# A change to a kernel

A Trainium2 kernel in Tile for eight cores. Each change is traced through the code before it is run; then its result is given, and at the end why.

## The inputs

From the reference program:

~~~python
D_MODEL = 2048
BATCH = 1
SEQ = 256
DEPTH = 1
CHUNK = 64
EPS = 1e-6
M_HEADS = 8
M_HEAD_DIM = D_MODEL // M_HEADS
M_WIDTH = M_HEADS * M_HEAD_DIM
M_CONV = 4
A_HEADS = 8
A_QK_DIM = D_MODEL // (2 * A_HEADS * 2) * 2
A_V_DIM = 2 * A_QK_DIM
A_QK_WIDTH = A_HEADS * 2 * A_QK_DIM
A_WIDTH = A_HEADS * A_V_DIM
Q_BLOCK = 128
ALIBI_SLOPES = 2.0 ** (-8.0 * np.arange(1, A_HEADS + 1) / A_HEADS)
D_FF = 5632
FF_CONV = 3
IN_SIZES = (2 * M_WIDTH,
            M_WIDTH,
            M_WIDTH,
            2 * M_HEADS,
            A_QK_WIDTH,
            A_QK_WIDTH,
            A_WIDTH,
            2 * D_MODEL)
IN_TOTAL = int(sum(IN_SIZES))
IN_SPLITS = [int(s) for s in np.cumsum(IN_SIZES)[:-1]]
kernel_name = 'hybrid_mlstm_diffattn_convffn'
_drawn_inputs = setup_float32
def setup_float32(seed: int = 0) -> dict:
    key = jax.random.key(0)
    ks = jax.random.split(key, 24)
    f32 = jnp.float32
    def nrm(k, shape, scale):
        return jax.random.normal(k, shape, f32) * scale
    def gain(k, n):
        return 1.0 + nrm(k, (DEPTH, n), 0.02)
    b_i = nrm(ks[3], (DEPTH, M_HEADS), 0.1)
    b_f = jnp.linspace(3.0, 6.0, M_HEADS, dtype=f32)[None, :] + nrm(ks[4], (DEPTH, M_HEADS), 0.1)
    return {
        'x': nrm(ks[0], (BATCH, SEQ, D_MODEL), 1.0),
        'g_pre_mix': gain(ks[1], D_MODEL),
        'w_in': nrm(ks[2], (DEPTH, D_MODEL, IN_TOTAL), D_MODEL ** -0.5),
        'b_gates': jnp.concatenate([b_i, b_f], axis=-1),
        'm_conv_w': nrm(ks[5], (DEPTH, M_CONV, 2 * M_WIDTH), M_CONV ** -0.5),
        'm_conv_b': nrm(ks[6], (DEPTH, 2 * M_WIDTH), 0.02),
        'm_head_norm': gain(ks[7], M_WIDTH),
        'lambda_q1': nrm(ks[8], (DEPTH, A_QK_DIM), 0.1),
        'lambda_k1': nrm(ks[9], (DEPTH, A_QK_DIM), 0.1),
        'lambda_q2': nrm(ks[10], (DEPTH, A_QK_DIM), 0.1),
        'lambda_k2': nrm(ks[11], (DEPTH, A_QK_DIM), 0.1),
        'a_head_norm': gain(ks[12], A_WIDTH),
        'w_branch_m': nrm(ks[13], (DEPTH, M_WIDTH, D_MODEL), M_WIDTH ** -0.5),
        'w_branch_a': nrm(ks[14], (DEPTH, A_WIDTH, D_MODEL), A_WIDTH ** -0.5),
        'w_out': nrm(ks[15], (DEPTH, D_MODEL, D_MODEL), D_MODEL ** -0.5),
        'g_post_mix': gain(ks[16], D_MODEL),
        'g_pre_ffn': gain(ks[17], D_MODEL),
        'w_up': nrm(ks[18], (DEPTH, D_MODEL, 2 * D_FF), D_MODEL ** -0.5),
        'ffn_conv_w': nrm(ks[19], (DEPTH, FF_CONV, 2 * D_FF), FF_CONV ** -0.5),
        'ffn_conv_b': nrm(ks[20], (DEPTH, 2 * D_FF), 0.02),
        'w_down': nrm(ks[21], (DEPTH, D_FF, D_MODEL), D_FF ** -0.5),
        'g_post_ffn': gain(ks[22], D_MODEL),
    }
def setup_float32(seed=0):
    import zlib
    import numpy as np
    out = dict(_drawn_inputs(seed))
    spreads = {}
    factors = {'m_conv_b': 8.0,
     'm_head_norm': 6.09,
     'a_head_norm': 4.23,
     'g_post_mix': 3.504,
     'g_pre_ffn': 3.415,
     'ffn_conv_b': 3.428,
     'g_post_ffn': 4.887}
    for name, (base, spread) in spreads.items():
        noise = np.random.default_rng([zlib.crc32(name.encode()), seed]).standard_normal(out[name].shape)
        drawn = base * np.exp(spread * noise) if base else spread * noise
        out[name] = __import__('jax').numpy.asarray(drawn.astype(out[name].dtype))
    for name, factor in factors.items():
        out[name] = (out[name] * factor).astype(out[name].dtype)
    return out
def setup_inputs():
    return {k: jnp.asarray(v).astype(jnp.bfloat16) for k, v in setup_float32(0).items()}
~~~

## The kernel

This version passes the check below. Parts that the changes do not touch are left out, as marked.

~~~python
import ml_dtypes
import numpy as np
import concourse.bass as bass
from concourse import mybir
ALL = ("core_a", "core_b", "hbm")
BF = mybir.dt.bfloat16
F32 = mybir.dt.float32
ACT = mybir.ActivationFunctionType
OP = mybir.AluOpType
AX = mybir.AxisListType
D = 2048
S = 256
KT = 16
W = 256
FF = 5632
FFC = 704
EPS = 1e-6
OFF = dict(mq=0, mk=2048, mv=4096, mo=6144, gi=8192, gf=8200, aq=8208, ak=10256, av=12304, gm=14352, ga=16400)
def input_shard_spec():
    return {
        "m_head_norm": (None, ALL),
        "a_head_norm": (None, ALL),
        "g_post_mix": (None, ALL),
        "g_post_ffn": (None, ALL),
        "w_branch_m": (None, None, ALL),
        "w_branch_a": (None, None, ALL),
        "w_out": (None, None, ALL),
        "w_down": (None, None, ALL),
    }
def _tables(nc):
    bf = ml_dtypes.bfloat16
    p = np.arange(128)
    ident = np.eye(128, dtype=np.float32)
    mask = np.where(p[None, :] >= p[:, None], 0.0, -1e30)
    cst = np.concatenate([ident, mask], 1).astype(bf)
    slopes = 2.0 ** (-8.0 * np.arange(1, 9) / 8)
    ali = np.zeros((8, 128, 384), np.float32)
    for q0, off, nk in ((0, 0, 128), (128, 128, 256)):
        q = q0 + p[:, None]
        k = np.arange(nk)[None, :]
        d = np.abs(q - k)
        ok = (k // 64) <= (q // 64)
        for h in range(8):
            ali[h, :, off:off + nk] = np.where(ok, -slopes[h] * d, -1e30)
    return nc.inline_tensor(cst, name="csttab"), nc.inline_tensor(ali.astype(bf), name="alitab")
def kernel(tc, ins, outs):
    nc = tc.nc
    G = [list(range(8))]
# ... lines 49 to 57 left out
    ):
        def P(shape, dt, name):
            return pp.tile(shape, dt, name=name)
        def O(shape, dt, name, off):
            return ov.tile(shape, dt, name=name, offset=off)
# ... lines 63 to 66 left out
        def after(ins_, dep):
            tc.add_manual_dep(ins_.ins, dep.ins.name, mybir.DependencyInfo(mybir.DependencyClass.Sync, mybir.DependencyReason.DATA), reason="load order")
        wq = []
        def wload(out, in_, gate=None):
            d = nc.sync.dma_start(out=out, in_=in_)
            if len(wq) >= 3:
                after(d, wq[-3])
            if gate is not None:
                after(d, gate)
            wq.append(d)
        ET = mybir.EngineType
        PE_, DV, AC, PL = ET.PE, ET.DVE, ET.Activation, ET.Pool
        gp = nc.gpsimd
        xt = O([128, 2, D], BF, "xt", 0)
        xsrc = ins["x"][0].rearrange("(j p) d -> p j d", p=128)
        cst = P([128, 256], BF, "cst")
        ident, mask = cst[:, 0:128], cst[:, 128:256]
        ptile = P([44, 128], BF, "ptile")
        wload(xt[:, 0, :], xsrc[:, 0, :])
        nc.sync.dma_start(out=ptile[0:16, :], in_=ins["g_pre_mix"][0].rearrange("(a b) -> a b", b=128))
        wload(xt[:, 1, :], xsrc[:, 1, :])
        spid = nc.sync.partition_id()
        wsrc = ins["w_in"][0].rearrange("(k p) c -> p k c", p=128)
        seg = {}
        segoff = {}
        for i, n in enumerate(("mv", "mq", "mk", "mo", "aq", "ak", "av", "gm", "ga")):
            segoff[n] = i * 8192 + (512 if i else 0)
        for n in ("mq", "mv", "mk", "mo", "aq", "ak", "av", "gm", "ga"):
            wid = 272 if n == "mv" else 256
            seg[n] = wp.tile([128, KT, wid], BF, name=f"w_{n}", offset=segoff[n])
            if n == "mv":
                wload(seg[n][:, :, 256:272], wsrc[:, :, OFF["gi"]:OFF["gi"] + 16])
            for h in range(2):
                ks = slice(h * 8, (h + 1) * 8)
                wload(seg[n][:, ks, 0:256], wsrc[:, ks, bass.ds(spid * 256 + OFF[n], 256)])
        wb = {}
        def load_wb(i):
            n = ("w_branch_m", "w_branch_a", "w_out")[i]
            wb[n] = wp.tile([128, KT, W], BF, name=n, offset=i * 8192 + (512 if i else 0))
            for h in range(2):
                ks = slice(h * 8, (h + 1) * 8)
                wload(wb[n][:, ks, :], ins[n][0].rearrange("(k p) c -> p k c", p=128)[:, ks, :])
        cw = P([5, 512], BF, "cw")
        gb = P([1, 2], BF, "gb")
        ali = P([128, 384], BF, "ali")
        fw = P([4, 2, FFC], BF, "fw")
        xo = P([128, 2, W], BF, "xo")
        gpo = P([128, W], BF, "gpo")
        gfo = P([128, W], BF, "gfo")
        def late_loads():
            gp.dma_start(out=ali[:], in_=ali_t[bass.ds(gpid, 1), :, :].rearrange("a p c -> (a p) c"))
            gp.dma_start(out=ptile[32:34, :], in_=ins["m_head_norm"][0].rearrange("(a b) -> a b", b=128))
            gp.dma_start(out=ptile[34:36, :], in_=ins["a_head_norm"][0].rearrange("(a b) -> a b", b=128))
            gp.dma_start(out=ptile[38:40, :], in_=ins["g_pre_ffn"][0, bass.ds(gpid * 256, 256)].rearrange("(a b) -> a b", b=128))
            gp.dma_start(out=ptile[16:32, :], in_=ins["g_pre_ffn"][0].rearrange("(a b) -> a b", b=128))
            gp.dma_start(out=ptile[36:38, :], in_=ins["g_post_mix"][0].rearrange("(a b) -> a b", b=128))
            for i, n in enumerate(("lambda_q1", "lambda_k1", "lambda_q2", "lambda_k2")):
                gp.dma_start(out=ptile[40 + i:41 + i, :], in_=ins[n][:, :])
            gp.dma_start(out=xo[:], in_=ins["x"][0, :, bass.ds(gpid * 256, 256)].rearrange("(j p) c -> p j c", p=128))
            gp.dma_start(out=gpo[:], in_=ins["g_post_mix"][0:1, :].to_broadcast([128, W]))
            gp.dma_start(out=gfo[:], in_=ins["g_post_ffn"][0:1, :].to_broadcast([128, W]))
            for i in range(2):
                gp.dma_start(out=fw[0:3, i, :], in_=ins["ffn_conv_w"][0, :, bass.ds(gpid * FFC + i * FF, FFC)])
                gp.dma_start(out=fw[3:4, i, :], in_=ins["ffn_conv_b"][:, bass.ds(gpid * FFC + i * FF, FFC)])
        def acc(shape=(128, W), dt=F32):
            return accp.tile(list(shape), dt, name="acc", tag="acc")
        def pm(shape, dt=F32):
            return mp.tile(list(shape), dt, name="pm", tag="pm")
        def pa(shape, dt=F32):
            return ap_.tile(list(shape), dt, name="pa", tag="pa")
        def mm(out, l, r, a, b):
            nc.tensor.matmul(out, l, r, start=a, stop=b)
        def rsqrt(out, in_, scale):
            nc.vector.tensor_scalar(out, in_, scale, EPS, OP.mult, OP.add)
            nc.gpsimd.tensor_tensor(out, out, nhalf[:, 0:out.shape[-1]], OP.pow)
        def rsqrt_act(out, in_):
            nc.scalar.activation(out, in_, ACT.Sqrt, bias=eps[:], scale=1.0 / D)
            nc.vector.reciprocal(out, out)
        def warm(i, func, src):
            nc.scalar.activation(dmy[:, i:i + 1], src, func, bias=eps[:], scale=0.0)
        def bcast(cols, ps):
            for j in range(2):
                dg = wk.tile([128, 128], F32, name="dg")
                nc.vector.tensor_scalar(dg[:], identf[:], cols[:, j:j + 1], None, OP.mult)
                mm(ps[:, j * 128:(j + 1) * 128], onesf[:], dg[:], True, True)
        identf = P([128, 128], F32, "identf")
        onesf = P([128, 128], F32, "onesf")
        onesb = P([128, 256], BF, "onesb")
        onerow = P([1, 256], F32, "onerow")
        nhalf = P([128, 2], F32, "nhalf")
        zrow = P([1, 256], F32, "zrow")
        negrow = P([1, 128], F32, "negrow")
        eps = P([128, 1], F32, "eps")
        dmy = P([128, 4], F32, "dmy")
        pT = P([128, 16], F32, "pT")
        hT = O([128, KT, S], BF, "hT", 8192)
        ss = P([128, 2], F32, "ss")
        rstd = P([128, 2], F32, "rstd")
        gbf = P([1, 2], F32, "gbf")
        hrstd = P([128, 2], F32, "hrstd")
        rbc = P([128, S], F32, "rbc")
        cT = P([128, 4, 5], F32, "cT")
        va = P([128, 2, 257], BF, "va")
        gs = P([128, 2, 2], F32, "gs")
        qk = P([128, 4, S], BF, "qk")
        def projT(n, m, mid=None):
            a = acc()
            for k in range(KT):
                mm(a[:], seg[n][:, k, m * 128:(m + 1) * 128], hT[:, k, :], k == 0, k == KT - 1)
                if k == 7 and mid is not None:
                    mid()
            return a
        def projK(n, j, wid, mid=None):
            a = acc([128, wid])
            for k in range(KT):
                mm(a[:], hT[:, k, j * 128:(j + 1) * 128], seg[n][:, k, 0:wid], k == 0, k == KT - 1)
                if k == 7 and mid is not None:
                    mid()
            return a
        cts = {}
        def conv_u(i, a):
            u = wk.tile([128, 3 + S], F32, name="u")
            nc.vector.memset(u[:, 0:3], 0.0)
            nc.vector.tensor_tensor(u[:, 3:], a[:], rbc[:], OP.mult)
            c = wk.tile([128, S], F32, name="c", tag="s1", bufs=3)
            nc.scalar.activation(c[:], u[:, 3:], ACT.Identity, bias=cT[:, i, 4:5], scale=cT[:, i, 3:4])
            cts[i] = (u, c)
        def conv_t(i):
            u, c = cts[i]
            for t in (2, 1, 0):
                nc.vector.scalar_tensor_tensor(c[:], u[:, t:t + S], cT[:, i, t:t + 1], c[:], OP.mult, OP.add)
        def conv_s(i):
            th = wk.tile([128, S], F32, name="th", tag="s2", bufs=3)
            nc.scalar.activation(th[:], cts[i][1][:], ACT.Tanh, scale=0.5)
            cts[i] += (th,)
        def conv_f(i):
            u, c, th = cts[i]
            nc.vector.scalar_tensor_tensor(qk[:, i, :], th[:], 1.0, c[:], OP.add, OP.mult)
        def xpose(j, q):
            t_ = acc([128, 8, 128], BF)
            for k in range(8):
                nc.tensor.transpose(t_[:, k, :], xt[:, j, (q * 8 + k) * 128:(q * 8 + k + 1) * 128], ident)
            return t_
        def xevict(t0_, t1_, j):
            js = slice(j * 128, (j + 1) * 128)
            def dve(t_, k0, k1, n):
                nc.vector.tensor_tensor(hT[:, k0 + k1:k0 + k1 + n, js], t_[:, k1:k1 + n, :], pT[:, k0 + k1:k0 + k1 + n].unsqueeze(2).to_broadcast([128, n, 128]), OP.mult)
            dve(t0_, 0, 0, 8)
            for k in range(5):
                nc.scalar.activation(hT[:, 8 + k, js], t1_[:, k, :], ACT.Copy, scale=pT[:, 8 + k:9 + k])
            dve(t1_, 8, 5, 3)
        ms = tc.manual_schedule(engines={PE_, DV, AC, PL})
        ms.__enter__()
        nc.scalar.dma_start(out=cst[:], in_=cst_t[:, :])
        nc.vector.memset(onesb[:], 1.0)
        nc.vector.memset(eps[:], EPS)
        apid = nc.scalar.partition_id()
        gpid = nc.gpsimd.partition_id()
        vpid = nc.vector.partition_id()
        ps = pm([128, 256])
        for i in range(13):
            mm(ps[:], onesb[:, 0:128], onesb[:], i == 0, i == 12)
        for i in range(2):
            nc.scalar.dma_start(out=cw[0:4, i * 256:(i + 1) * 256], in_=ins["m_conv_w"][0, :, bass.ds(apid * 256 + i * 2048, 256)])
            gp.dma_start(out=cw[4:5, i * 256:(i + 1) * 256], in_=ins["m_conv_b"][:, bass.ds(gpid * 256 + i * 2048, 256)])
        gp.dma_start(out=gb[:, 0:1], in_=ins["b_gates"][:, bass.ds(gpid, 1)])
        gp.dma_start(out=gb[:, 1:2], in_=ins["b_gates"][:, bass.ds(gpid + 8, 1)])
        warm(0, ACT.Exp, eps[:])
        nc.vector.memset(onesf[:], 1.0)
        nc.vector.memset(onerow[:], 1.0)
        nc.vector.memset(nhalf[:], -0.5)
        nc.vector.memset(zrow[:], 0.0)
        nc.vector.memset(negrow[:], -1.0)
        nc.vector.memset(va[:, :, 256:257], 1.0)
        nc.vector.tensor_copy(identf[:], ident)
        t00 = xpose(0, 0)
        ps = pa([128, 16], BF)
        nc.tensor.transpose(ps[:, 0:16], ptile[0:16, :], ident[0:16, 0:16])
        nc.vector.tensor_copy(pT[:], ps[:, 0:16])
        t01 = xpose(0, 1)
        xevict(t00, t01, 0)
        t10 = xpose(1, 0)
        t11 = xpose(1, 1)
        xevict(t10, t11, 1)
        junk = [O([128, D], BF, f"junk{j}", 32768 + 4096 * j) for j in range(2)]
        nc.scalar.activation(junk[0][:], xt[:, 0, :], ACT.Square, accum_out=ss[:, 0:1])
        nc.vector.scalar_tensor_tensor(junk[1][:], xt[:, 1, :], 1.0, xt[:, 1, :], OP.mult, OP.mult, accum_out=ss[:, 1:2])
        rsqrt(rstd[:], ss[:], 1.0 / D)
        cm1 = tc.collective(replica_groups=G, shared_outs=[t[:] for t in shared1], sems=8)
        cc = cm1.__enter__()
        sems = list(cc.sems)
        AG3 = "R p f -> S p R f"
        def gather(dst, src, pat="R p s f -> S p R s f"):
            sem = sems.pop(0)
            inc = cc.remote_dma_broadcast_einops(dst, src, remote_sem=sem, repeat=pat)
            cc.wait_inc(sem, inc, acquire=[dst])
        qa = [projT("mq", m) for m in range(2)]
        ps = pa([128, 4, 8], BF)
        for i in range(4):
            nc.tensor.transpose(ps[:, i, 0:5], cw[:, i * 128:(i + 1) * 128], ident[0:5, 0:5])
        nc.vector.tensor_copy(cT[:], ps[:, :, 0:5])
        def mv_evict(j, a):
            nc.vector.tensor_scalar(gs[:, j, :], a[:, bass.ds(vpid + 256, 2, step=8)], rstd[:, j:j + 1], None, OP.mult)
            nc.scalar.activation(va[:, j, 0:256], a[:, 0:256], ACT.Copy, scale=rstd[:, j:j + 1])
        a = projK("mv", 0, 272)
        ps = pm([128, S])
        bcast(rstd, ps)
        mv_evict(0, a)
        nc.vector.tensor_copy(rbc[:], ps[:])
        late_loads()
        conv_u(0, qa[0])
        conv_u(1, qa[1])
        conv_t(0)
        conv_s(0)
        a = projK("mv", 1, 272)
        mv_evict(1, a)
        conv_t(1)
        conv_s(1)
        nc.vector.tensor_scalar(hrstd[:], rstd[:], 0.5, None, OP.mult)
        nc.vector.tensor_copy(gbf[:], gb[:])
        conv_f(0)
        conv_f(1)
        load_wb(0)
        load_wb(1)
        irow = P([1, S], F32, "irow")
        frow = P([1, S], F32, "frow")
        fab = P([1, S], F32, "fab")
        Br = P([1, S], F32, "Br")
        Mr = P([1, S], F32, "Mr")
        acol = P([128, 4], F32, "acol")
        def gate_rows():
            ps = pm([1, 512])
            for g in range(2):
                for j in range(2):
                    mm(ps[:, g * 256 + j * 128:g * 256 + (j + 1) * 128], gs[:, j, g:g + 1], identf[:], True, True)
            nc.vector.tensor_scalar(frow[:], ps[:, 256:512], gbf[:, 1:2], None, OP.add)
            nc.vector.tensor_scalar(irow[:], ps[:, 0:256], gbf[:, 0:1], None, OP.add)
            nc.vector.scalar_tensor_tensor(fab[:], frow[:], -1.0, frow[:], OP.mult, OP.max)
            nc.scalar.activation(fab[:], fab[:], ACT.Exp, scale=-1.0)
        def gate_scans():
            nc.scalar.activation(fab[:], fab[:], ACT.Ln, bias=1.0)
            nc.vector.scalar_tensor_tensor(fab[:], frow[:], 0.0, fab[:], OP.min, OP.subtract)
            nc.vector.tensor_tensor_scan(Br[:], onerow[:], fab[:], 0.0, OP.mult, OP.add)
            nc.vector.tensor_tensor(irow[:], irow[:], Br[:], OP.subtract)
            nc.vector.tensor_tensor_scan(Mr[:], zrow[:], irow[:], 0.0, OP.add, OP.max)
            nc.vector.tensor_tensor(Br[:], Br[:], Mr[:], OP.add)
            nc.scalar.activation(Br[:], Br[:], ACT.Exp, scale=-1.0)
        Pm = []
        def mlstm_weights():
            ew = pm([128, 384])
            for s_ in range(2):
                n = 256 - 128 * s_
                mm(ew[:, s_ * 256:s_ * 256 + n], negrow[:], Mr[:, s_ * 128:256], True, False)
                mm(ew[:, s_ * 256:s_ * 256 + 128], ident, mask, False, True)
            ps = pm([128, 4])
            for j in range(2):
                mm(ps[:, j:j + 1], irow[:, j * 128:(j + 1) * 128], onerow[:, 0:1], True, True)
            for j in range(2):
                mm(ps[:, 2 + j:3 + j], Br[:, j * 128:(j + 1) * 128], onerow[:, 0:1], True, True)
            nc.vector.tensor_copy(acol[:], ps[:])
            es = []
            for s_ in range(2):
                n = 256 - 128 * s_
                e = P([128, n], F32, f"Ew{s_}")
                nc.scalar.activation(e[:], ew[:, s_ * 256:s_ * 256 + n], ACT.Exp, bias=acol[:, s_:s_ + 1])
                es.append(e)
            return es
        def mlstm_scores():
            for s_ in range(2):
                n = 256 - 128 * s_
                ps = pa([128, 256])
                for d in range(2):
                    mm(ps[:, 0:n], qk[:, 2 + d, s_ * 128:(s_ + 1) * 128], qk[:, d, s_ * 128:256], d == 0, d == 1)
                p_ = P([128, n], BF, f"Pm{s_}")
                nc.vector.scalar_tensor_tensor(p_[:], ps[:, 0:n], 0.25 / 16.0, ew[s_][:], OP.mult, OP.mult)
                Pm.append(p_)
        hn = P([128, 2, W], F32, "hn")
        hms = P([128, 2], F32, "hms")
# ... lines 345 to 348 left out
        def mlstm_values():
            for j in range(2):
                ps = pm([128, 257])
                if j == 0:
                    mm(ps[:], Pm[0][:, 0:128], va[:, 0, :], True, True)
                else:
                    mm(ps[:], Pm[0][:, 128:256], va[:, 0, :], True, False)
                    mm(ps[:], Pm[1][:], va[:, 1, :], False, True)
                den = wk.tile([128, 1], F32, name="den")
                nc.vector.scalar_tensor_tensor(den[:], ps[:, 256:257], -1.0, acol[:, 2 + j:3 + j], OP.mult, OP.max)
                nc.vector.tensor_tensor(den[:], ps[:, 256:257], den[:], OP.max)
                nc.vector.reciprocal(den[:], den[:])
                nc.vector.tensor_scalar(hn[:, j, :], ps[:, 0:256], den[:], None, OP.mult)
                jk = wk.tile([128, W], BF, name="jk")
                nc.scalar.activation(jk[:], hn[:, j, :], ACT.Square, accum_out=hms[:, j:j + 1])
            for j in range(2):
                h1 = wk.tile([128, W], F32, name="h1")
                nc.vector.scalar_tensor_tensor(h1[:], tos[j][:], 1.0, hn[:, j, :], OP.add, OP.mult)
                h1s.append(h1)
            rsqrt(hr[:], hms[:], 1.0 / W)
        def mlstm_norm():
            for j in range(2):
                h2 = wk.tile([128, W], BF, name="h2")
                nc.vector.tensor_scalar(h2[:], h1s[j][:], hr[:, j:j + 1], 0.5, OP.mult, OP.mult)
                h2s.append(h2)
        def mlstm_out():
            for j in range(2):
                ps = pm([128, 2, 128], BF)
                for s_ in range(2):
                    nc.tensor.transpose(ps[:, s_, :], h2s[j][:, s_ * 128:(s_ + 1) * 128], ident)
                nc.vector.tensor_scalar(hm_mine[:, j, 0, :], ps[:, 0, :], mhn(0), None, OP.mult)
                nc.scalar.activation(hm_mine[:, j, 1, :], ps[:, 1, :], ACT.Copy, scale=mhn(1))
                gather(hm_all[:, j], hm_mine[:, j])
# ... lines 382 to 389 left out
        def params_a():
            ps = pa([128, 44], BF)
            nc.tensor.transpose(ps[:], ptile[:], ident[0:44, 0:44])
            nc.vector.tensor_copy(pT2[:], ps[:])
            nc.vector.tensor_scalar(ahn_t[:], pT2[:, 34:36], 0.8, None, OP.mult)
            nc.vector.tensor_tensor(lp[:, 0:1], pT2[:, 40:41], pT2[:, 41:42], OP.mult)
            nc.vector.tensor_tensor(lp[:, 1:2], pT2[:, 42:43], pT2[:, 43:44], OP.mult)
        def params_b():
            ps = pa([128, 2])
            mm(ps[:], onesf[:], lp[:], True, True)
            nc.scalar.activation(le[:], ps[:], ACT.Exp)
            nc.vector.scalar_tensor_tensor(nlam[:], le[:, 1:2], -0.2, le[:, 0:1], OP.add, OP.subtract)
# ... lines 402 to 405 left out
        def a_evict(i, a):
            nc.vector.scalar_tensor_tensor(aT[:, i, :], a[:], float(128 ** -0.5) if i < 2 else 1.0, rbc[:], OP.mult, OP.mult)
        def attn_scores():
# ... lines 409 to 417 left out
            for qt in range(2):
                nk = 128 * (qt + 1)
                nmx = wk.tile([128, 2], F32, name="nmx")
                nc.vector.tensor_reduce(nmx[:], st_[qt][:, :, 0:nk], AX.X, OP.max, negate=True)
                e = wk.tile([128, 2, 256], F32, name="e")
                l = wk.tile([128, 2], F32, name="l")
# ... lines 424 to 427 left out
            for qt in range(2):
# ... lines 429 to 432 left out
                t0 = wk.tile([128, 256], F32, name="t0")
                nc.vector.tensor_scalar(t0[:, 0:nk], e[:, 0, 0:nk], l[:, 0:1], None, OP.mult)
                at = wk.tile([128, 256], BF, name="at")
                nc.vector.scalar_tensor_tensor(at[:, 0:nk], e[:, 1, 0:nk], l[:, 1:2], t0[:, 0:nk], OP.mult, OP.add)
                ats.append(at)
        def attn_probsT():
            for qt in range(2):
                ps = pa([128, 2, 128], BF)
                for s_ in range(qt + 1):
                    nc.tensor.transpose(ps[:, s_, :], ats[qt][:, s_ * 128:(s_ + 1) * 128], ident)
                atT = wk.tile([128, 2, 128], BF, name="atT")
                nc.vector.tensor_copy(atT[:, 0:qt + 1, :], ps[:, 0:qt + 1, :])
                atTs.append(atT)
        def attn_values():
            ams = wk.tile([128, 2], F32, name="ams")
            pss = []
            for qt in range(2):
                ps = pa([128, 256])
                for s_ in range(qt + 1):
                    mm(ps[:], atTs[qt][:, s_, :], av[:, s_, :], s_ == 0, s_ == qt)
                jk = wk.tile([128, W], BF, name="jk")
                nc.scalar.activation(jk[:], ps[:], ACT.Square, accum_out=ams[:, qt:qt + 1])
                pss.append(ps)
            rsqrt(ams[:], ams[:], 1.0 / W)
            for qt in range(2):
                on = wk.tile([128, W], BF, name="on")
                nc.vector.tensor_scalar(on[:], pss[qt][:], ams[:, qt:qt + 1], None, OP.mult)
                ons.append(on)
        def attn_out():
            for qt in range(2):
                ps = pa([128, 2, 128], BF)
                for s_ in range(2):
                    nc.tensor.transpose(ps[:, s_, :], ons[qt][:, s_ * 128:(s_ + 1) * 128], ident)
                nc.vector.tensor_scalar(aoT[:, qt, 0, :], ps[:, 0, :], ahn(0), None, OP.mult)
                nc.scalar.activation(aoT[:, qt, 1, :], ps[:, 1, :], ACT.Copy, scale=ahn(1))
                gather(ha_all[:, qt], aoT[:, qt])
        ka = [projT("mk", 0, gate_rows)]
        gate_scans()
        ka.append(projT("mk", 1))
        load_wb(2)
        conv_u(2, ka[0])
        conv_u(3, ka[1])
        moa = [projK("mo", j, 256) for j in range(2)]
        ew = mlstm_weights()
        for i in (2, 3):
            conv_t(i)
            conv_s(i)
        for j in range(2):
            to = P([128, W], BF, f"to{j}")
            nc.scalar.activation(to[:], moa[j][:], ACT.Tanh, scale=hrstd[:, j:j + 1])
            tos.append(to)
        for i in (2, 3):
            conv_f(i)
        usrc = ins["w_up"][0].rearrange("(k p) c -> p k c", p=128)
        uA, uB = [], []
        def usl(i, c0, n, ks):
            return usrc[:, ks, bass.ds(spid * FFC + i * FF + c0, n)]
        def load_uA(i):
            uA.append(wp.tile([128, KT, 256], BF, name=f"uA{i}", offset=25088 + i * 8192))
            for h in range(2):
                ks = slice(h * 8, (h + 1) * 8)
                wload(uA[i][:, ks], usl(i, 0, 256, ks))
        def load_uB(c, gate=None):
            ks = slice(4 * c, 4 * c + 4)
            t = wp.tile([128, 4, 896], BF, name=f"uB{c}", offset=25088 + 16384 + c * 7168)
            uB.append(t)
            wload(t[:, :, 0:448], usl(0, 256, 448, ks), gate)
            wload(t[:, :, 448:512], usl(1, 640, 64, ks), gate)
            wload(t[:, :, 512:896], usl(1, 256, 384, ks), gate)
        def upw(i, k):
            if i < 4:
                return uA[i % 2][:, k, (i // 2) * 128:(i // 2) * 128 + 128]
            c = (i // 2 - 2) * 128
            c = 384 if i == 10 else c if i % 2 == 0 else 512 + c
            return uB[k // 4][:, k % 4, c:c + 128]
# ... lines 508 to 523 left out
        def merge_gate(i, mid):
            a = projT("gm" if i < 2 else "ga", i % 2, mid)
            g = wk.tile([128, S], F32, name="g")
            nc.vector.tensor_tensor(g[:], a[:], rbc[:], OP.mult)
            nc.scalar.activation(mg[:, i, :], g[:], ACT.Tanh, scale=0.5)
        fT = P([128, 11, 4], F32, "fT")
        fwm = P([4, 128], BF, "fwm")
        def ffn_taps():
            nc.vector.tensor_copy(fwm[:, 0:64], fw[:, 0, 640:704])
            nc.vector.tensor_copy(fwm[:, 64:128], fw[:, 1, 640:704])
            ps = pm([128, 11, 4], BF)
            for i in range(11):
                src = fwm[:] if i == 10 else fw[:, i % 2, (i // 2) * 128:(i // 2 + 1) * 128]
                nc.tensor.transpose(ps[:, i, :], src, ident[0:4, 0:4])
            nc.vector.tensor_copy(fT[:], ps[:])
# ... lines 539 to 545 left out
        t1s = [wk.tile([128, S], F32, name="t1") for m in range(2)]
        for j in range(2):
# ... lines 548 to 553 left out
            for m in range(2):
# ... lines 555 to 557 left out
                t2 = wk.tile([128, 128], F32, name="t2")
# ... lines 559 to 569 left out
        def mix_mm(j):
            a = acc()
            for s_ in range(2):
                for r in range(8):
                    mm(a[:], z_all[:, j, s_, r, :], wb["w_out"][:, 2 * r + s_, :], s_ == 0 and r == 0, s_ == 1 and r == 7)
            return a
        def mix_stat(j, a):
            jk = wk.tile([128, W], BF, name="jk")
            nc.scalar.activation(jk[:], a[:], ACT.Square, scale=0.5, accum_out=st[:, j:j + 1])
            gather(st_all[:, j].unsqueeze(2), st[:, j:j + 1], AG3)
        def mix_g(j, a):
            nc.vector.scalar_tensor_tensor(gmx[:, j, :], a[:], 0.5, gpo[:], OP.mult, OP.mult)
        def resid(j):
            tot = wk.tile([128, 1], F32, name="tot")
            nc.vector.tensor_reduce(tot[:], st_all[:, j], AX.X, OP.add)
            rsqrt_act(r1[:, j:j + 1], tot[:])
            nc.vector.scalar_tensor_tensor(x2[:, j, :], gmx[:, j, :], r1[:, j:j + 1], xo[:, j, :], OP.mult, OP.add)
        def h2_out(j):
            ps = pm([128, 2, 128], BF)
            for s_ in range(2):
                nc.tensor.transpose(ps[:, s_, :], x2[:, j, s_ * 128:(s_ + 1) * 128], ident)
            for s_ in range(2):
                nc.vector.tensor_scalar(h2m[:, j, s_, :], ps[:, s_, :], g2o(s_), None, OP.mult)
                gather(h2_all[:, j, s_], h2m[:, j, s_], AG3)
        def keep_warm(n):
            ps = pa([128, 256])
            for i in range(n):
                mm(ps[:], onesb[:, 0:128], onesb[:], i == 0, i == n - 1)
# ... lines 598 to 606 left out
        s5_all = P([128, 2, 8, 2], F32, "s5_all")
        shared2 = (h2_all, y_all, x2_all, *ac_all, s2_all, s5_all, st_all)
        with tc.collective(replica_groups=G, shared_outs=[t[:] for t in shared2], sems=20) as cc:
# ... lines 610 to 621 left out
            for j in range(2):
                jk = wk.tile([128, W], BF, name="jk")
# ... lines 624 to 629 left out
            for j in range(6):
                np_ = 128 if j < 5 else 64
                t = wp.tile([np_, 8, W], BF, name=f"wdn{j}", offset=j * 4096)
                wdn.append(t)
                wload(t[:], dsrc[j * 128:j * 128 + np_, :, :], hl)
            KO = [2 * r + s_ for s_ in range(2) for r in range(8)]
            def up(i, a, j):
                js = slice(0, 256) if j is None else slice(j * 128, (j + 1) * 128)
                jj = slice(0, 2) if j is None else j
                for k in KO:
                    mm(a[:, js], upw(i, k), h2_all[:, jj, k % 2, k // 2, :], k == 0, k == KT - 1)
                return a
            def evict_u(a):
                u = wk.tile([128, 3 + S], F32, name="u")[:, 0:S]
                nc.vector.tensor_tensor(u, a[:], rbc2[:], OP.mult)
                return u
            def conv0(i, u):
                c = wk.tile([128, S], F32, name="fc", bufs=4)
                nc.scalar.activation(c[:], u, ACT.Identity, bias=fT[:, i, 3:4], scale=fT[:, i, 2:3])
                return c
            def conv12(i, u, c):
                nc.vector.scalar_tensor_tensor(c[:, 1:], u[:, 0:S - 1], fT[:, i, 1:2], c[:, 1:], OP.mult, OP.add)
                nc.vector.scalar_tensor_tensor(c[:, 2:], u[:, 0:S - 2], fT[:, i, 0:1], c[:, 2:], OP.mult, OP.add)
            def glu(j, ag, av_):
                ug, uv = evict_u(ag), evict_u(av_)
                cg, cv = conv0(2 * j, ug), conv0(2 * j + 1, uv)
                conv12(2 * j, ug, cg)
                ge = wk.tile([128, S], F32, name="ge", tag="s2", bufs=3)
                nc.scalar.activation(ge[:], cg[:], ACT.Gelu_apprx_tanh)
                conv12(2 * j + 1, uv, cv)
                am = P([128, S], BF, f"am{j}")
                nc.vector.tensor_tensor(am[:], ge[:], cv[:], OP.mult)
                gather(ac_all[j][:], am[:], AG3)
# ... lines 663 to 673 left out
            for j in range(5):
# ... lines 675 to 677 left out
                else:
                    glu(j, up(2 * j, acc(), None), up(2 * j + 1, acc(), None))
            u = evict_u(up(10, acc(), None))
            c = conv0(10, u)
            conv12(10, u, c)
            ge = wk.tile([128, S], F32, name="ge", tag="s2", bufs=3)[0:64, :]
# ... lines 684 to 686 left out
            gather(ac_all[5][:], am[:], AG3)
            nc.scalar.activation(dmy[0:64, 2:3], ge[:, 0:1], ACT.Sqrt, bias=eps[0:64, :], scale=0.0)
            s5 = P([128, 2, 2], F32, "s5")
            yg = P([128, 2, W], BF, "yg")
            osrc = outs[0][0].rearrange("(j p) c -> j p c", p=128)
            def down(y, j, c0, n):
                for p_ in range(6):
                    for r in range(8):
                        mm(y, ac_all[p_][:, r, j * 128:(j + 1) * 128], wdn[p_][:, r, c0:c0 + n], p_ == 0 and r == 0, p_ == 5 and r == 7)
            def final(j, na):
                t5 = wk.tile([128, 1], F32, name="t5")
                nc.vector.tensor_reduce(t5[:], s5_all[:, j, :, 0:na], AX.XY, OP.add)
                rsqrt_act(t5[:], t5[:])
                o = O([128, 8, W], BF, f"o{j}", j * 4096)
                for g in range(2):
                    rs = slice(4 * g, 4 * g + 4)
                    for h in range(1 if j == 0 else 2):
                        hs = slice(0, 256) if j == 0 else slice(h * 128, (h + 1) * 128)
                        src = y_all[:, 0, rs, :] if j == 0 else y1_all[:, h, rs, :]
                        if g == 1:
                            nc.scalar.activation(o[:, rs, hs], src, ACT.Copy, scale=t5[:])
                        else:
                            nc.vector.tensor_scalar(o[:, rs, hs], src, t5[:], None, OP.mult)
                    nc.vector.tensor_tensor(o[:, rs, :], o[:, rs, :], x2_all[:, j, rs, :], OP.add)
                    nc.sync.dma_start(out=osrc[j][:, g * 1024:(g + 1) * 1024], in_=o[:, rs, :])
            def stat5(j, h, y, jk):
                nc.scalar.activation(jk[:], y[:], ACT.Square, accum_out=s5[:, j, h:h + 1])
            y = acc()
            down(y[:], 0, 0, 256)
            stat5(0, 0, y, wk.tile([128, W], BF, name="jk"))
            gather(s5_all[:, 0, :, 0:1], s5[:, 0, 0:1], AG3)
            nc.vector.tensor_tensor(yg[:, 0, :], y[:], gfo[:], OP.mult)
            gather(y_all[:, 0], yg[:, 0, :], AG3)
            ys = [acc([128, 128]) for h in range(2)]
            down(ys[0][:], 1, 0, 128)
            final(0, 1)
            stat5(1, 0, ys[0], wk.tile([128, 128], BF, name="jk1"))
            nc.vector.tensor_tensor(yg[:, 1, 0:128], ys[0][:], gfo[:, 0:128], OP.mult)
            gather(y1_all[:, 0], yg[:, 1, 0:128], AG3)
            down(ys[1][:], 1, 128, 128)
            stat5(1, 1, ys[1], wk.tile([128, 128], BF, name="jk1"))
            gather(s5_all[:, 1], s5[:, 1, :], AG3)
            nc.vector.tensor_tensor(yg[:, 1, 128:256], ys[1][:], gfo[:, 128:256], OP.mult)
            gather(y1_all[:, 1], yg[:, 1, 128:256], AG3)
            final(1, 2)
        ms.__exit__(None, None, None)
~~~

## The check

Each version is built for the chip and then run in the instruction-level simulator with its race detector on. The run must end, and the outputs must be finite and agree with the reference within bounds. A version can fail by a data race, a semaphore race, a deadlock, NaN or inf, wrong values, a read of memory that it has not written, or a refusal by the build. The simulator fills memory that was never written with NaN and refuses most reads of bytes that still belong to an earlier tile. Tile gives a tile its slot at its first write; tiles of one tag take their slots in the order in which the code first writes them, while other ready work may be reordered; a deadlock over slots is found when the kernel is built. The race detector takes semaphore waits and drains, with what follows from them, as order. Queue order serves between TensorE's matmuls and transposes, except in the row-tile case below; on another engine it does not order a compute instruction's write after an earlier compute instruction's read, whatever the distance. It also counts as data races, when nothing orders them, two engines on one PSUM bank and 32-partition quadrant, reads included; two matmuls from different row tiles of one tiling mode into one bank and quadrant; and two Pool instructions in which different Q7 cores both read or both write the same 16 partitions, the cores being counted from each operand's start partition. A wait on an engine's compute instruction covers its earlier compute instructions. Most reads of SBUF or PSUM bytes last written under another tensor's name are refused, padding included.

## Change 1, to the kernel above

~~~diff
--- before.py
+++ after.py
@@ -32,9 +32,10 @@
     p = np.arange(128)
     ident = np.eye(128, dtype=np.float32)
     mask = np.where(p[None, :] >= p[:, None], 0.0, -1e30)
-    cst = np.concatenate([ident, mask], 1).astype(bf)
+    cst = ident.astype(bf)
     slopes = 2.0 ** (-8.0 * np.arange(1, 9) / 8)
-    ali = np.zeros((8, 128, 384), np.float32)
+    ali = np.zeros((8, 128, 640), np.float32)
+    ali[:, :, 384:512] = mask
     for q0, off, nk in ((0, 0, 128), (128, 128, 256)):
         q = q0 + p[:, None]
         k = np.arange(nk)[None, :]
@@ -79,8 +80,8 @@
         gp = nc.gpsimd
         xt = O([128, 2, D], BF, "xt", 0)
         xsrc = ins["x"][0].rearrange("(j p) d -> p j d", p=128)
-        cst = P([128, 256], BF, "cst")
-        ident, mask = cst[:, 0:128], cst[:, 128:256]
+        cst = P([128, 128], BF, "cst")
+        ident = cst[:]
         ptile = P([44, 128], BF, "ptile")
         wload(xt[:, 0, :], xsrc[:, 0, :])
         nc.sync.dma_start(out=ptile[0:16, :], in_=ins["g_pre_mix"][0].rearrange("(a b) -> a b", b=128))
@@ -108,7 +109,7 @@
                 wload(wb[n][:, ks, :], ins[n][0].rearrange("(k p) c -> p k c", p=128)[:, ks, :])
         cw = P([5, 512], BF, "cw")
         gb = P([1, 2], BF, "gb")
-        ali = P([128, 384], BF, "ali")
+        ali = P([128, 640], BF, "ali")
         fw = P([4, 2, FFC], BF, "fw")
         xo = P([128, 2, W], BF, "xo")
         gpo = P([128, W], BF, "gpo")
@@ -155,7 +156,6 @@
         onerow = P([1, 256], F32, "onerow")
         nhalf = P([128, 2], F32, "nhalf")
         zrow = P([1, 256], F32, "zrow")
-        negrow = P([1, 128], F32, "negrow")
         eps = P([128, 1], F32, "eps")
         dmy = P([128, 4], F32, "dmy")
         pT = P([128, 16], F32, "pT")
@@ -202,19 +202,16 @@
         def conv_f(i):
             u, c, th = cts[i]
             nc.vector.scalar_tensor_tensor(qk[:, i, :], th[:], 1.0, c[:], OP.add, OP.mult)
-        def xpose(j, q):
-            t_ = acc([128, 8, 128], BF)
-            for k in range(8):
-                nc.tensor.transpose(t_[:, k, :], xt[:, j, (q * 8 + k) * 128:(q * 8 + k + 1) * 128], ident)
+        def xpose(j, k0, n, t_):
+            for k in range(n):
+                nc.tensor.transpose(t_[:, k, :], xt[:, j, (k0 + k) * 128:(k0 + k + 1) * 128], ident)
             return t_
-        def xevict(t0_, t1_, j):
+        def xev_dve(t_, j, k0, n):
             js = slice(j * 128, (j + 1) * 128)
-            def dve(t_, k0, k1, n):
-                nc.vector.tensor_tensor(hT[:, k0 + k1:k0 + k1 + n, js], t_[:, k1:k1 + n, :], pT[:, k0 + k1:k0 + k1 + n].unsqueeze(2).to_broadcast([128, n, 128]), OP.mult)
-            dve(t0_, 0, 0, 8)
-            for k in range(5):
-                nc.scalar.activation(hT[:, 8 + k, js], t1_[:, k, :], ACT.Copy, scale=pT[:, 8 + k:9 + k])
-            dve(t1_, 8, 5, 3)
+            nc.vector.tensor_tensor(hT[:, k0:k0 + n, js], t_[:, 0:n, :], pT[:, k0:k0 + n].unsqueeze(2).to_broadcast([128, n, 128]), OP.mult)
+        def xev_act(t_, j, k0, n):
+            for k in range(n):
+                nc.scalar.activation(hT[:, k0 + k, j * 128:(j + 1) * 128], t_[:, k, :], ACT.Copy, scale=pT[:, k0 + k:k0 + k + 1])
         ms = tc.manual_schedule(engines={PE_, DV, AC, PL})
         ms.__enter__()
         nc.scalar.dma_start(out=cst[:], in_=cst_t[:, :])
@@ -236,18 +233,19 @@
         nc.vector.memset(onerow[:], 1.0)
         nc.vector.memset(nhalf[:], -0.5)
         nc.vector.memset(zrow[:], 0.0)
-        nc.vector.memset(negrow[:], -1.0)
         nc.vector.memset(va[:, :, 256:257], 1.0)
         nc.vector.tensor_copy(identf[:], ident)
-        t00 = xpose(0, 0)
         ps = pa([128, 16], BF)
         nc.tensor.transpose(ps[:, 0:16], ptile[0:16, :], ident[0:16, 0:16])
         nc.vector.tensor_copy(pT[:], ps[:, 0:16])
-        t01 = xpose(0, 1)
-        xevict(t00, t01, 0)
-        t10 = xpose(1, 0)
-        t11 = xpose(1, 1)
-        xevict(t10, t11, 1)
+        tx = []
+        for j in range(2):
+            tx.append((xpose(j, 0, 8, acc([128, 8, 128], BF)), xpose(j, 8, 5, acc([128, 8, 128], BF)), xpose(j, 13, 3, pm([128, 8, 128], BF))))
+        for j in range(2):
+            xev_dve(tx[j][0], j, 0, 8)
+            xev_act(tx[j][1], j, 8, 5)
+        for j in range(2):
+            xev_dve(tx[j][2], j, 13, 3)
         junk = [O([128, D], BF, f"junk{j}", 32768 + 4096 * j) for j in range(2)]
         nc.scalar.activation(junk[0][:], xt[:, 0, :], ACT.Square, accum_out=ss[:, 0:1])
         nc.vector.scalar_tensor_tensor(junk[1][:], xt[:, 1, :], 1.0, xt[:, 1, :], OP.mult, OP.mult, accum_out=ss[:, 1:2])
@@ -261,26 +259,67 @@
             inc = cc.remote_dma_broadcast_einops(dst, src, remote_sem=sem, repeat=pat)
             cc.wait_inc(sem, inc, acquire=[dst])
         qa = [projT("mq", m) for m in range(2)]
+        def mv_evict(j, a):
+            nc.vector.tensor_scalar(gs[:, :, j], a[:, bass.ds(vpid + 256, 2, step=8)], rstd[:, j:j + 1], None, OP.mult)
+            nc.scalar.activation(va[:, j, 0:256], a[:, 0:256], ACT.Copy, scale=rstd[:, j:j + 1])
+        ps = pm([128, S])
+        bcast(rstd, ps)
+        nc.vector.tensor_copy(rbc[:], ps[:])
+        grow = O([1, 128, 4], F32, "grow", 32768)
+        ab = O([1, 128, 4], F32, "ab", 34816)
+        frow = O([1, S], F32, "frow", 36864)
+        arow = O([1, S], F32, "arow", 37888)
+        fab = O([1, S], F32, "fab", 38912)
+        Br = O([1, S], F32, "Br", 39936)
+        Mr = P([1, 1, S], F32, "Mr")
+        Mbc = P([128, S], F32, "Mbc")
+        acol = P([128, 2, 2], F32, "acol")
+        dE = P([128, 384], F32, "dE")
+        def grow_v(t, g):
+            return t[:, :, 2 * g:2 * g + 2].rearrange("o p j -> o j p")
+        def jp(t):
+            return t.rearrange("o (j p) -> o j p", j=2)
+        def gate_rows():
+            nc.scalar.dma_start(out=grow[:].rearrange("o p q -> o (p q)"), in_=gs[:].rearrange("p g j -> p (g j)"))
+        def gate_log():
+            nc.vector.tensor_scalar(jp(frow[:]), grow_v(grow, 1), gbf[:, 1:2], None, OP.add)
+            nc.vector.scalar_tensor_tensor(fab[:], frow[:], -1.0, frow[:], OP.mult, OP.max)
+            nc.scalar.activation(fab[:], fab[:], ACT.Exp, scale=-1.0)
+            nc.scalar.activation(fab[:], fab[:], ACT.Ln, bias=1.0)
+        def gate_scans():
+            nc.vector.scalar_tensor_tensor(fab[:], frow[:], 0.0, fab[:], OP.min, OP.subtract)
+            nc.vector.tensor_tensor_scan(Br[:], onerow[:], fab[:], 0.0, OP.mult, OP.add)
+            nc.vector.scalar_tensor_tensor(jp(arow[:]), grow_v(grow, 0), gbf[:, 0:1], jp(Br[:]), OP.add, OP.subtract)
+            nc.scalar.activation(grow_v(ab, 0), jp(arow[:]), ACT.Copy)
+            nc.vector.tensor_tensor_scan(Mr[:, 0, :], zrow[:], arow[:], 0.0, OP.add, OP.max)
+            nc.vector.tensor_tensor(Br[:], Br[:], Mr[:, 0, :], OP.add)
+            nc.scalar.dma_start(out=Mbc[:].unsqueeze(0), in_=Mr[:].to_broadcast([1, 128, S]))
+            nc.scalar.activation(grow_v(ab, 1), jp(Br[:]), ACT.Exp, scale=-1.0)
+            nc.scalar.dma_start(out=acol[:].rearrange("p g j -> p (g j)"), in_=ab[:].rearrange("o p q -> o (p q)"))
+        Pm, ew = [], []
+        def mlstm_weights():
+            nc.vector.scalar_tensor_tensor(dE[:, 0:256], Mbc[:], -1.0, ali[:, 384:640], OP.mult, OP.add)
+            nc.vector.scalar_tensor_tensor(dE[:, 256:384], Mbc[:, 128:256], -1.0, ali[:, 384:512], OP.mult, OP.add)
+            for s_ in range(2):
+                n = 256 - 128 * s_
+                d = dE[:, s_ * 256:s_ * 256 + n]
+                nc.scalar.activation(d, d, ACT.Exp, bias=acol[:, 0, s_:s_ + 1])
+                ew.append(d)
+        a = projK("mv", 0, 272)
         ps = pa([128, 4, 8], BF)
         for i in range(4):
             nc.tensor.transpose(ps[:, i, 0:5], cw[:, i * 128:(i + 1) * 128], ident[0:5, 0:5])
         nc.vector.tensor_copy(cT[:], ps[:, :, 0:5])
-        def mv_evict(j, a):
-            nc.vector.tensor_scalar(gs[:, j, :], a[:, bass.ds(vpid + 256, 2, step=8)], rstd[:, j:j + 1], None, OP.mult)
-            nc.scalar.activation(va[:, j, 0:256], a[:, 0:256], ACT.Copy, scale=rstd[:, j:j + 1])
-        a = projK("mv", 0, 272)
-        ps = pm([128, S])
-        bcast(rstd, ps)
         mv_evict(0, a)
-        nc.vector.tensor_copy(rbc[:], ps[:])
         late_loads()
         conv_u(0, qa[0])
         conv_u(1, qa[1])
         conv_t(0)
-        conv_s(0)
         a = projK("mv", 1, 272)
         mv_evict(1, a)
+        gate_rows()
         conv_t(1)
+        conv_s(0)
         conv_s(1)
         nc.vector.tensor_scalar(hrstd[:], rstd[:], 0.5, None, OP.mult)
         nc.vector.tensor_copy(gbf[:], gb[:])
@@ -288,49 +327,6 @@
         conv_f(1)
         load_wb(0)
         load_wb(1)
-        irow = P([1, S], F32, "irow")
-        frow = P([1, S], F32, "frow")
-        fab = P([1, S], F32, "fab")
-        Br = P([1, S], F32, "Br")
-        Mr = P([1, S], F32, "Mr")
-        acol = P([128, 4], F32, "acol")
-        def gate_rows():
-            ps = pm([1, 512])
-            for g in range(2):
-                for j in range(2):
-                    mm(ps[:, g * 256 + j * 128:g * 256 + (j + 1) * 128], gs[:, j, g:g + 1], identf[:], True, True)
-            nc.vector.tensor_scalar(frow[:], ps[:, 256:512], gbf[:, 1:2], None, OP.add)
-            nc.vector.tensor_scalar(irow[:], ps[:, 0:256], gbf[:, 0:1], None, OP.add)
-            nc.vector.scalar_tensor_tensor(fab[:], frow[:], -1.0, frow[:], OP.mult, OP.max)
-            nc.scalar.activation(fab[:], fab[:], ACT.Exp, scale=-1.0)
-        def gate_scans():
-            nc.scalar.activation(fab[:], fab[:], ACT.Ln, bias=1.0)
-            nc.vector.scalar_tensor_tensor(fab[:], frow[:], 0.0, fab[:], OP.min, OP.subtract)
-            nc.vector.tensor_tensor_scan(Br[:], onerow[:], fab[:], 0.0, OP.mult, OP.add)
-            nc.vector.tensor_tensor(irow[:], irow[:], Br[:], OP.subtract)
-            nc.vector.tensor_tensor_scan(Mr[:], zrow[:], irow[:], 0.0, OP.add, OP.max)
-            nc.vector.tensor_tensor(Br[:], Br[:], Mr[:], OP.add)
-            nc.scalar.activation(Br[:], Br[:], ACT.Exp, scale=-1.0)
-        Pm = []
-        def mlstm_weights():
-            ew = pm([128, 384])
-            for s_ in range(2):
-                n = 256 - 128 * s_
-                mm(ew[:, s_ * 256:s_ * 256 + n], negrow[:], Mr[:, s_ * 128:256], True, False)
-                mm(ew[:, s_ * 256:s_ * 256 + 128], ident, mask, False, True)
-            ps = pm([128, 4])
-            for j in range(2):
-                mm(ps[:, j:j + 1], irow[:, j * 128:(j + 1) * 128], onerow[:, 0:1], True, True)
-            for j in range(2):
-                mm(ps[:, 2 + j:3 + j], Br[:, j * 128:(j + 1) * 128], onerow[:, 0:1], True, True)
-            nc.vector.tensor_copy(acol[:], ps[:])
-            es = []
-            for s_ in range(2):
-                n = 256 - 128 * s_
-                e = P([128, n], F32, f"Ew{s_}")
-                nc.scalar.activation(e[:], ew[:, s_ * 256:s_ * 256 + n], ACT.Exp, bias=acol[:, s_:s_ + 1])
-                es.append(e)
-            return es
         def mlstm_scores():
             for s_ in range(2):
                 n = 256 - 128 * s_
@@ -338,7 +334,7 @@
                 for d in range(2):
                     mm(ps[:, 0:n], qk[:, 2 + d, s_ * 128:(s_ + 1) * 128], qk[:, d, s_ * 128:256], d == 0, d == 1)
                 p_ = P([128, n], BF, f"Pm{s_}")
-                nc.vector.scalar_tensor_tensor(p_[:], ps[:, 0:n], 0.25 / 16.0, ew[s_][:], OP.mult, OP.mult)
+                nc.vector.scalar_tensor_tensor(p_[:], ps[:, 0:n], 0.25 / 16.0, ew[s_], OP.mult, OP.mult)
                 Pm.append(p_)
         hn = P([128, 2, W], F32, "hn")
         hms = P([128, 2], F32, "hms")
@@ -355,7 +351,7 @@
                     mm(ps[:], Pm[0][:, 128:256], va[:, 0, :], True, False)
                     mm(ps[:], Pm[1][:], va[:, 1, :], False, True)
                 den = wk.tile([128, 1], F32, name="den")
-                nc.vector.scalar_tensor_tensor(den[:], ps[:, 256:257], -1.0, acol[:, 2 + j:3 + j], OP.mult, OP.max)
+                nc.vector.scalar_tensor_tensor(den[:], ps[:, 256:257], -1.0, acol[:, 1, j:j + 1], OP.mult, OP.max)
                 nc.vector.tensor_tensor(den[:], ps[:, 256:257], den[:], OP.max)
                 nc.vector.reciprocal(den[:], den[:])
                 nc.vector.tensor_scalar(hn[:, j, :], ps[:, 0:256], den[:], None, OP.mult)
@@ -466,14 +462,13 @@
                 nc.vector.tensor_scalar(aoT[:, qt, 0, :], ps[:, 0, :], ahn(0), None, OP.mult)
                 nc.scalar.activation(aoT[:, qt, 1, :], ps[:, 1, :], ACT.Copy, scale=ahn(1))
                 gather(ha_all[:, qt], aoT[:, qt])
-        ka = [projT("mk", 0, gate_rows)]
-        gate_scans()
-        ka.append(projT("mk", 1))
+        ka = [projT("mk", m) for m in range(2)]
         load_wb(2)
         conv_u(2, ka[0])
+        gate_log()
         conv_u(3, ka[1])
+        gate_scans()
         moa = [projK("mo", j, 256) for j in range(2)]
-        ew = mlstm_weights()
         for i in (2, 3):
             conv_t(i)
             conv_s(i)
@@ -483,6 +478,7 @@
             tos.append(to)
         for i in (2, 3):
             conv_f(i)
+        mlstm_weights()
         usrc = ins["w_up"][0].rearrange("(k p) c -> p k c", p=128)
         uA, uB = [], []
         def usl(i, c0, n, ks):
@@ -693,20 +689,22 @@
                 for p_ in range(6):
                     for r in range(8):
                         mm(y, ac_all[p_][:, r, j * 128:(j + 1) * 128], wdn[p_][:, r, c0:c0 + n], p_ == 0 and r == 0, p_ == 5 and r == 7)
-            def final(j, na):
-                t5 = wk.tile([128, 1], F32, name="t5")
-                nc.vector.tensor_reduce(t5[:], s5_all[:, j, :, 0:na], AX.XY, OP.add)
-                rsqrt_act(t5[:], t5[:])
-                o = O([128, 8, W], BF, f"o{j}", j * 4096)
+            t5 = P([128, 2], F32, "t5")
+            os_ = [O([128, 8, W], BF, f"o{j}", j * 4096) for j in range(2)]
+            def rms5(j, na):
+                nc.vector.tensor_reduce(t5[:, j:j + 1], s5_all[:, j, :, 0:na], AX.XY, OP.add)
+                rsqrt_act(t5[:, j:j + 1], t5[:, j:j + 1])
+            def final(j):
+                o, t = os_[j], t5[:, j:j + 1]
                 for g in range(2):
                     rs = slice(4 * g, 4 * g + 4)
                     for h in range(1 if j == 0 else 2):
                         hs = slice(0, 256) if j == 0 else slice(h * 128, (h + 1) * 128)
                         src = y_all[:, 0, rs, :] if j == 0 else y1_all[:, h, rs, :]
                         if g == 1:
-                            nc.scalar.activation(o[:, rs, hs], src, ACT.Copy, scale=t5[:])
+                            nc.scalar.activation(o[:, rs, hs], src, ACT.Copy, scale=t)
                         else:
-                            nc.vector.tensor_scalar(o[:, rs, hs], src, t5[:], None, OP.mult)
+                            nc.vector.tensor_scalar(o[:, rs, hs], src, t, None, OP.mult)
                     nc.vector.tensor_tensor(o[:, rs, :], o[:, rs, :], x2_all[:, j, rs, :], OP.add)
                     nc.sync.dma_start(out=osrc[j][:, g * 1024:(g + 1) * 1024], in_=o[:, rs, :])
             def stat5(j, h, y, jk):
@@ -719,14 +717,16 @@
             gather(y_all[:, 0], yg[:, 0, :], AG3)
             ys = [acc([128, 128]) for h in range(2)]
             down(ys[0][:], 1, 0, 128)
-            final(0, 1)
-            stat5(1, 0, ys[0], wk.tile([128, 128], BF, name="jk1"))
+            rms5(0, 1)
             nc.vector.tensor_tensor(yg[:, 1, 0:128], ys[0][:], gfo[:, 0:128], OP.mult)
             gather(y1_all[:, 0], yg[:, 1, 0:128], AG3)
+            stat5(1, 0, ys[0], wk.tile([128, 128], BF, name="jk1"))
+            final(0)
             down(ys[1][:], 1, 128, 128)
             stat5(1, 1, ys[1], wk.tile([128, 128], BF, name="jk1"))
             gather(s5_all[:, 1], s5[:, 1, :], AG3)
             nc.vector.tensor_tensor(yg[:, 1, 128:256], ys[1][:], gfo[:, 128:256], OP.mult)
             gather(y1_all[:, 1], yg[:, 1, 128:256], AG3)
-            final(1, 2)
+            rms5(1, 2)
+            final(1)
         ms.__exit__(None, None, None)
~~~

### Trace

**1. Hunks in order.**
- `_tables`: `cst` shrinks to the identity [128,128]; `ali` grows to [8,128,640], with the mask in 384:512.
- `cst` and `ali` tiles resized, `ident` is now `cst[:]`; `negrow` removed.
- `xpose`/`xevict` become `xpose`, `xev_dve`, `xev_act`, with four `acc` tiles and two `pm` tiles.
- `gs` is written as [p, g, j]; the `rbc` broadcast moves earlier.
- Gate rows move to `ov` offsets 32768 to 40960. Three ACT-queue DMAs replace the matmuls: `grow`, `Mbc`, `acol`.
- `mlstm_weights` runs on VectorE and ScalarE through `dE`.
- `conv_s(0)` is later; `gate_log`, `gate_scans` and `mlstm_weights` get new call sites.
- `acol[:, 1, j:j+1]` in `mlstm_values`.
- `final` is split into `rms5` and `final`; `t5` is persistent.

**2. Tables.** Do the masks read correctly? `ali[:, :, 384:512] = mask` leaves 512:640 at 0 from `np.zeros`. The loop writes 0:128 and 128:384 only. For s_=0, `ali[:, 384:640]` gives the triangle and then zeros, as the removed matmuls did with `mask` on the first 128 columns. For s_=1, 384:512 is the triangle again. `ali_t[bass.ds(gpid, 1), :, :]` takes all 640 columns and the tile is [128,640], so every byte read has a writer.

**3. Identity.** `ident = cst[:]` is filled by `cst_t[:, :]`, now 128 wide. Slices such as `ident[0:44, 0:44]` still work. In the printed lines the only users of `mask` and `negrow` were the removed matmuls.

**4. Transposes.** Each `[128, 8, 128]` BF tile takes 8·128·2 = 2048 bytes, one bank. For j=0 the k groups are 0..7, 8..12 and 13..15; j=1 repeats them, so all 16 hT rows are filled. The `pm` tile has 3 of 8 blocks written, and `t_[:, 0:n, :]` with n=3 reads just those.

Could PE hang on a slot? The pool sizes are in left-out lines. Suppose `acc` had two slots. PE then stops at `xpose(1, 0, ...)` until `xev_dve(tx[0][0])`, which follows the `pT` copy on VectorE and needs only the first transposes. `xev_act(tx[0][1])` frees the second slot likewise. With one `pm` slot, `xpose(1, 13, ...)` waits for `xev_dve(tx[0][2])`, which sits behind `xev_dve(tx[1][0])`; PE issued that tile's transposes earlier. No cycle forms at these sizes.

**5. Early broadcast.** `bcast(rstd, ps)` needs `rstd`, finished by `rsqrt` before `qa`. VectorE makes two `dg` tiles and copies `rbc`. `conv_u(0)` reads `rbc` later. The `cT` transposes precede `conv_u(0)`, which reads `cT`.

**6. Gate layout.** `gs[:, :, j]` holds g=0 from column vpid+256 (input gate) and g=1 from vpid+264 (forget gate). The DMA to `grow` flattens (p, g, j), so `grow[0, p, 2g+j]` = gs[p, g, j]. `grow_v(grow, 1)` has shape [1,2,128] over j, p; `jp(frow)` is the same shape. Element j=1, p=5 lands at 133, token 133. `gbf` is copied before `gate_log` is called.

Do the DMA shapes [1,512] and [128,4] meet a refusal? The passing output DMA pairs `osrc[j][:, g * 1024:(g + 1) * 1024]` of [128,1024] with `o[:, rs, :]` of [128,4,256], so equal shapes are not required. That line does not exercise differing leading dims; both sides do count 512 elements.

**7. Scan arithmetic.** `fab` = exp(-|f|), then ln(1+·), then min(f,0) minus it: log-sigmoid as before. `arow` = (i + b) − Br equals the old `irow`. `Mr` scans `arow` with `zrow`. `Br + Mr` is formed after `arow` has read `Br`, both on VectorE, where Tile tracks the write-after-read. `ab` gets columns 0:2 from `arow` and 2:4 from exp(−Br), all 512 elements before the `acol` DMA. `acol[p, 0, s]` is the exponential bias and `acol[p, 1, j]` the denominator floor, matching both users.

**8. Mbc broadcast.** The source `Mr[:].to_broadcast([1, 128, S])` repeats one row; the Trainium skill's DMA page says a source may repeat. The destination `Mbc[:].unsqueeze(0)` is [1,128,256], with partitions in dim 1. The same page says the DGE takes the partition from dim 0 and applies later steps inside the row. Is this that trap? The leading dim has size 1, and the page's rule for choosing engines works on the slowest non-size-1 dim, which here is the 128-partition dim. Whether the builder drops the unit dim is not printed. If it does, destination row p is partition p; the printed lines do not show the trap firing, but this stays a risk.

**9. Weights.** `dE[:, 0:256]` = −Mbc + mask row, then exp in place with bias `acol[:, 0, 0:1]`; 256:384 uses `Mbc[:, 128:256]`, tokens 128..255. These equal the old `Ew0` and `Ew1`. `mlstm_scores` uses `ew[s_]` without `[:]`; it is already an AP of width n. `ew` is filled when `mlstm_weights()` is called.

**10. Overlay bytes.** `grow` 32768–34816, `ab` to 36864, `frow` to 37888, `arow` to 38912, `fab` to 39936, `Br` to 40960. They are disjoint and cover exactly the two `junk` tiles. The last accesses of `junk` are the ACT Square and the VectorE square, both before `rsqrt(rstd)`, and `gs` depends on `rstd`. Could a gate tile wait for a holder that waits for it? Among the printed tiles, no. The `ov` offsets of the tiles in `shared1` and `shared2` are left out, so an overlap with a tile already held by `cm1` cannot be excluded or assumed.

**11. Queue waits.** ACT order around the gates: the `grow` DMA waits for `gs`; Exp waits for `fab`; Ln; the copy into `ab` waits for `arow`; the `Mbc` DMA waits for `Mr`; Exp of `Br`; the `acol` DMA. VectorE needs Ln's result for `gate_scans`, and Ln depends only on earlier VectorE work. PE takes part in none of these gate steps. `c` (tag s1, 3 bufs) has its fourth tile in `conv_u(3)`, after `conv_f(0)` released the first. `th` still starts in the order 0, 1, 2, 3.

**12. Space.** The `pp` pool loses about 4 KiB of rows, `negrow`, half of `cst` and the 1.5 KiB of `Ew`, and gains `Mbc`, `dE` and 512 bytes of `ali`: a net reduction.

**13. Tail.** The gathers remain in the order s5(0), y(0), y1(0), s5(1), y1(1), so semaphores pop as before. `rms5(0,1)` fills `t5[:, 0:1]` before `final(0)`, and `rms5(1,2)` fills column 1 before `final(1)`. ACT waits for s5(0) before `stat5(1, 0, ...)`, as it did before the change; every core sends s5(0) earlier, so no core waits on itself. `ys[0]` is read by VectorE and then ACT in one bank; the two readers only swap order, and Tile's bank tracking keeps a same-bank pair of engines apart. The `os_` tiles keep offsets 0 and 4096 and take slots only at first write.

**14. Weighing.** No certain fault was found. The riskiest new access is the `Mbc` DMA, closed only as far as `Mr[:].to_broadcast([1, 128, S])` and `Mbc[:].unsqueeze(0)` agree element by element. The unseen owners of the `ov` range are the second risk, and would show as a deadlock. The forecast is that the version passes.

Verdict before the run: it passes the check (chance of passing: 66 in 100).

### Result

The version was refused by the build.

~~~text
ValueError: I-495: neuron-cc cannot compile the DMA traced at kernel.py:345. Its destination access pattern on Mbc_331 is [[1, 1], [256, 128], [1, 256]] ([step, count] in elements, after Bass reshaped it to match the other side), starting at element 0. Dim 0 has a step of 1, but dim 0 on SB visits partitions, which are 256 elements apart in this tensor. To stay inside one partition, make that partition dim 0 with a count of 1 and put the steps in later dims, for example tile[p : p + 1, :].rearrange("o (a b) -> o a b", b=...). To visit several partitions, step a multiple of 256 elements, or issue one DMA for each step of dim 0.
~~~

## Trying a fix

Step 8 named this access but left it open whether the builder drops the unit dim. The message settles that: `Mbc[:].unsqueeze(0)` reaches the build as [[1, 1], [256, 128], [1, 256]]. Dim 0, which alone chooses SBUF partitions, has count 1 and step 1, and the 128 rows of 256 F32 elements sit in a later dim. A repair must put the step of 256 with count 128 first, so the destination becomes plain `Mbc[:]`. The source must keep its unit dim, because `Mr` lives on one partition and its 128 repeats are steps of 0 inside that partition. The change's other two SBUF-to-SBUF DMAs, into `grow` and `acol`, already start with the partition dim on both sides, so they need no edit.

~~~diff
--- before.py
+++ after.py
@@ -294,5 +294,5 @@
             nc.vector.tensor_tensor_scan(Mr[:, 0, :], zrow[:], arow[:], 0.0, OP.add, OP.max)
             nc.vector.tensor_tensor(Br[:], Br[:], Mr[:, 0, :], OP.add)
-            nc.scalar.dma_start(out=Mbc[:].unsqueeze(0), in_=Mr[:].to_broadcast([1, 128, S]))
+            nc.scalar.dma_start(out=Mbc[:], in_=Mr[:].to_broadcast([1, 128, S]))
             nc.scalar.activation(grow_v(ab, 1), jp(Br[:]), ACT.Exp, scale=-1.0)
             nc.scalar.dma_start(out=acol[:].rearrange("p g j -> p (g j)"), in_=ab[:].rearrange("o p q -> o (p q)"))
~~~

`Mbc[:]` starts with its 128 partitions and both sides still count 32768 elements in the same order, so every row receives `Mr`. No tile, wait or byte is added. The chief risk is that Bass matches the shapes [128, 256] and [1, 128, 256] by giving the destination a unit dim again. The refusal may also have hidden one at the `acol` DMA, or an overlap in the left-out `ov` tiles. A pass is somewhat more likely than not. Chance of passing: 62 in 100.

The patched version passed the check.

The patched version passed, so the `Mbc` destination was the only fault the check met, and `grow` and `acol` passed as written. It was not run on a chip. The patch cures the fault for the check and gives up nothing of the change. "A repair must put the step of 256 with count 128 first" is too strong: the message also allows "issue one DMA for each step of dim 0". Nor did a run show that "The source must keep its unit dim".

## Why change 1 failed

The deciding rule comes from the message: dim 0 of a DMA's SBUF operand visits partitions, so, as the message puts it, its step is to be a multiple of the partition row (256 elements here). The Trainium skill's DMA page agrees on the main part: the DGE takes the partition from dim 0 only and applies later steps inside that row. The clause on a unit dim's step is the builder's own. Before the change no DMA carried `Mr`: a matmul of `negrow` with `Mr` spread it over the partitions.

On a chip. The build refuses this version, so no program exists and nothing reaches a chip.

The trace in hindsight. Step 8 went wrong. It quoted `Mbc[:].unsqueeze(0)`, named the right trap, then let it go on "If it does, destination row p is partition p". That cleared the line only if the unit dim were dropped, leaning on the engine-count rule about the slowest non-size-1 dim, which says how many engines share a DMA and not which dim carries partitions. Writing the pattern out would have shown the partition steps in dim 1, so step 8's clause "the printed lines do not show the trap firing" was false. Step 14 then forecast a pass over a risk left open.

Step 12 holds, though it leaves out `t5`. The removed rows are `irow`, `frow`, `fab` and `Br`, 4 KiB, with `Mr` kept. Adding `negrow` 512 bytes, `cst` 256 and `Ew` 1536 gives 6400 removed; `Mbc` 1024, `dE` 1536 and `ali` 512 give 3072 added, and `t5` adds 8 before padding. The net reduction stands.

Step 14's second risk, the `ov` range of step 10, is the same in the patched version, which passed.

To carry over. When a DMA's SBUF operand that covers several partitions gains a leading unit dim through `unsqueeze(0)` to match the other side, write out its [step, count] list and check that dim 0 is the one that steps whole partition rows. A rule about how a DMA is spread over engines does not settle which dim carries the partitions.
